# A change to a kernel

A Trainium2 kernel in Tile. Each change is traced through the code before it is run; then its result is given, and at the end why.

## The inputs

From the reference program:

~~~python
D_MODEL = 1024
BATCH = 1
SEQ = 512
DEPTH = 4
N_MIXERS = 3
N_MLA_LAYERS = (DEPTH + 2) // 3
N_SWA_LAYERS = (DEPTH + 1) // 3
N_FOX_LAYERS = DEPTH // 3
BLOCK = 128
NEG_INF = -1e30
RMS_EPS = 1e-6
LN_EPS = 1e-5
DEEPNORM_ALPHA = (2 * DEPTH) ** 0.25
DEEPNORM_BETA = (8 * DEPTH) ** -0.25
MLA_HEADS = 16
MLA_NOPE_DIM = 64
MLA_ROPE_DIM = 32
MLA_V_DIM = 64
MLA_Q_RANK = 384
MLA_KV_RANK = 256
ROPE_THETA = 10000.0
MLA_WIDTH = MLA_HEADS * MLA_V_DIM
MLA_IN = MLA_Q_RANK + MLA_KV_RANK + MLA_ROPE_DIM + MLA_WIDTH
SWA_Q_HEADS = 16
SWA_KV_HEADS = 4
SWA_GROUP = SWA_Q_HEADS // SWA_KV_HEADS
SWA_HEAD_DIM = 64
WINDOW = 128
SWA_WIDTH = SWA_Q_HEADS * SWA_HEAD_DIM
SWA_KV_WIDTH = SWA_KV_HEADS * SWA_HEAD_DIM
SWA_IN = 2 * SWA_WIDTH + 2 * SWA_KV_WIDTH
FOX_HEADS = 16
FOX_HEAD_DIM = 64
FOX_WIDTH = FOX_HEADS * FOX_HEAD_DIM
FOX_IN = 4 * FOX_WIDTH + FOX_HEADS
DEPTH_2 = 1
HEAD_DIM = 64
MIX_WIDTH = D_MODEL
GROUP_WIDTH = MIX_WIDTH // 4
CONV_WIDTH = 3
IDX_HEADS = 8
def setup_inputs(seed=0):
    out = dict(first_inputs(seed))
    for name, value in second_inputs(seed + 1).items():
        if name != "x":
            out[name + "_2"] = value
    return out
def setup_inputs(seed=0):
    import zlib
    import numpy as np
    out = dict(_drawn_inputs(seed))
    spreads = {}
    factors = {'mla_q_norm': 8.0, 'mla_kv_norm': 8.0, 'swa_sinks': 7.72, 'g_ple_2': 23.548}
    for name, (base, spread) in spreads.items():
        noise = np.random.default_rng([zlib.crc32(name.encode()), seed]).standard_normal(out[name].shape)
        drawn = base * np.exp(spread * noise) if base else spread * noise
        out[name] = jnp.asarray(drawn.astype(out[name].dtype))
    for name, factor in factors.items():
        out[name] = (out[name] * factor).astype(out[name].dtype)
    return out
~~~

## The kernel

This version passes the check below. Parts that the changes do not touch are left out, as marked.

~~~python
from contextlib import ExitStack
import numpy as np
import concourse.bass as bass
import concourse.tile as tile
from concourse import mybir
from concourse._compat import with_exitstack
F32 = mybir.dt.float32
R = mybir.dt.float32r
AF = mybir.ActivationFunctionType
ALU = mybir.AluOpType
PSUM = bass.MemoryType.PSUM
P, S, D, T = 128, 512, 1024, 4
ALPHA = 8.0 ** 0.25
NEG = -1e30
SWAP16 = [(i + 16) % 32 for i in range(32)]
BUFS = dict(x=4, act=8, wr=3, wh=8, wl=8, f=6, st=6)
PS_BUFS = dict(acc=3, s=2, t=2, o=1)
def _r12(a):
    m, e = np.frexp(a)
    return np.ldexp(np.round(m * 4096.0) / 4096.0, e)
def constants():
    c = {}
# ... lines 23 to 32 left out
    cos, sin = np.cos(ang).T, np.sin(ang).T
    c["c_cos"] = np.tile(np.concatenate([cos, cos]), (4, 1))
    c["c_sin"] = np.tile(np.concatenate([-sin, sin]), (4, 1))
    t = np.arange(S, dtype=np.float64)
    aq = np.zeros((16, 5, S))
# ... lines 38 to 44 left out
        aq[h] = np.stack([a0, a1, a - a0 - a1, np.full(S, sh), np.full(S, s8 - sh)])
# ... lines 46 to 52 left out
    win = np.repeat(np.array([2, 4, 8, 16]), 64)[:, None]
# ... lines 54 to 56 left out
class Act:
    def __init__(s, hi, lo, n):
        s.hi, s.lo, s.n = hi, lo, n
    def h(s, k):
        return s.hi[k // 4][:, k % 4]
    def l(s, k):
        return s.lo[k // 4][:, k % 4]
class Kern:
    def __init__(s, ctx, tc, I, C):
        s.tc, s.nc, s.I, s.C = tc, tc.nc, I, C
        s.ctx = ctx
        s.sb = ctx.enter_context(tc.tile_pool(name="sb", bufs=1))
        s.dram = ctx.enter_context(tc.tile_pool(name="dram", bufs=1, space=bass.MemoryType.DRAM))
        s.phase_pool, s.phase_tags = None, {}
        s.ps = ctx.enter_context(tc.tile_pool(name="ps", bufs=1, space=PSUM))
        nc = s.nc
        s.ident = s.const("c_ident")
        s.mask = s.const("c_mask")
        s.ones = s.sb.tile([P, P], F32, name="ones")
        nc.vector.memset(s.ones, 1.0)
        s.small = s.sb.tile([P, 8], F32, name="small")
# ... lines 78 to 81 left out
    def const(s, name, dt=F32):
        a = s.C[name]
        t = s.sb.tile(list(a.shape), dt, name=name)
        s.nc.sync.dma_start(t, a)
        return t
    def t(s, tag, shape, dt=F32, name=None):
        if tag in s.phase_tags:
            return s.phase_pool.tile(shape, dt, name=name or tag, tag=tag, bufs=s.phase_tags[tag])
        return s.sb.tile(shape, dt, name=name or tag, tag=tag, bufs=BUFS[tag])
    def phase(s, ctx, tags):
        s.phase_pool = ctx.enter_context(s.tc.tile_pool(name="ph", bufs=1, reuse_waits="tile"))
        s.phase_tags = tags
    def p(s, tag):
        return s.ps.tile([P, S], F32, name="ps_" + tag, tag="ps_" + tag, bufs=PS_BUFS[tag])
    def act(s, n):
        u = -(-n // 4)
        return Act([s.t("act", [P, 4, S], R) for _ in range(u)], [s.t("act", [P, 4, S], R) for _ in range(u)], n)
    def w(s, W, k0, kn, c0, cn, th="wh", tl="wl"):
        nc = s.nc
        raw = s.t("wr", [P, kn, cn])
        nc.sync.dma_start(raw, W[k0 * P:(k0 + kn) * P, c0:c0 + cn].rearrange("(k p) c -> p k c", p=P))
        h = s.t(th, [P, kn, cn], R)
        l = s.t(tl, [P, kn, cn], R) if isinstance(tl, str) else tl
        nc.scalar.copy(h, raw)
        nc.gpsimd.tensor_sub(l, raw, h.bitcast(F32))
        return h, l
    def mm3(s, out, lh, ll, rh, rl, first, last):
        mm = s.nc.tensor.matmul
        mm(out, lh, rh, start=first, stop=False)
        mm(out, lh, rl, start=False, stop=False)
        mm(out, ll, rh, start=False, stop=last)
    def proj(s, W, c0, m, a, n0=0, n1=S, tag="acc"):
        out = s.p(tag)
        for u in range(0, a.n, 4):
            kn = min(4, a.n - u)
            h, l = s.w(W, u, kn, c0, m)
            for k in range(kn):
                s.mm3(out[:m, n0:n1], h[:, k], l[:, k], a.h(u + k)[:, n0:n1], a.l(u + k)[:, n0:n1],
                      u + k == 0, u + k == a.n - 1)
        return out
    def split(s, src, hi, lo):
        s.nc.scalar.copy(hi, src)
        s.nc.vector.tensor_sub(lo, src, hi.bitcast(F32))
    def pair_split(s, ps, tiles):
        nc = s.nc
        for e, (hi, lo) in enumerate(tiles):
            src = ps[64 * e:64 * e + 64]
            nc.scalar.copy(hi[:64], src)
            nc.vector.tensor_sub(lo[:64], src, hi[:64].bitcast(F32))
    def to_T(s, x, t, a, grp=(0, 1)):
        nc = s.nc
        for g in grp:
            ps = s.p("t")
            for k in range(4):
                nc.tensor.transpose(ps[:, k * P:(k + 1) * P], x[:, (4 * g + k) * P:(4 * g + k + 1) * P], s.ident)
            v = ps.rearrange("p (k c) -> p k c", k=4)
            s.split(v, a.hi[g][:, :, t * P:(t + 1) * P], a.lo[g][:, :, t * P:(t + 1) * P])
    def bcast_row(s, row, tag):
        n = row.shape[-1]
        t = s.t(tag, [P, n])
        s.nc.sync.dma_start(t, bass.AP(tensor=row.tensor, offset=row.offset, ap=[[0, P], [1, n]]))
        return t
    def out_proj(s, W, o, evac, banks=None):
        for half in range(2):
            if half == 0:
                us = [s.w(W, k, 1, 0, 512) for k in range(o.n)]
            elif "hid" in s.phase_tags:
                us = [s.w(W, k, 1, 512, 512) for k in range(o.n)]
            elif "cq" in s.phase_tags:
                us = [s.w(W, k, 1, 512, 512, "qk", (["f"] * 6 + ["ptl"] * 2)[k]) for k in range(o.n)]
            else:
                lo = [s.t("v", [P, 2, S], R) for _ in range(o.n // 2)]
                us = [s.w(W, k, 1, 512, 512, "qk", lo[k // 2][:, k % 2:k % 2 + 1]) for k in range(o.n)]
            for t in range(T):
                out = s.p(banks[half][t] if banks else "acc")
                for k in range(o.n):
                    h, l = us[k]
                    c = slice(t * P, (t + 1) * P)
                    s.mm3(out, o.h(k)[:, c], o.l(k)[:, c], h[:, 0], l[:, 0], k == 0, k == o.n - 1)
                evac(t, half, out)
    def layer_end(s, W, o, li, g_next):
        nc = s.nc
        nxt = s.act(8)
        gn = s.bcast_row(g_next, "v") if g_next is not None else None
        g = s.bcast_row(s.I["ln_g"][li], "v")
        b = s.bcast_row(s.I["ln_b"][li], "v")
        stats = s.sb.tile([P, T, 2, 6], F32, name="stats", tag="stats", bufs=2)
        mv = s.sb.tile([P, T, 4], F32, name="mv", tag="mv", bufs=2)
        def evac(t, half, ps):
            x = s.x[t][:, half * 512:half * 512 + 512]
            nc.vector.scalar_tensor_tensor(x, x, ALPHA, ps, op0=ALU.mult, op1=ALU.add)
            nc.vector.bn_stats(stats[:, t, half], x)
            if half == 0:
                return
            nc.vector.bn_aggr(mv[:, t, 0:2], stats[:, t].rearrange("p a b -> p (a b)"))
            nc.vector.tensor_scalar_add(mv[:, t, 2:3], mv[:, t, 1:2], 1e-5)
            nc.gpsimd.tensor_tensor(mv[:, t, 3:4], mv[:, t, 2:3], s.small[:, 0:1], op=ALU.pow)
            x = s.x[t]
            nc.vector.tensor_scalar(x, x, mv[:, t, 0:1], mv[:, t, 3:4], op0=ALU.subtract, op1=ALU.mult)
            nc.vector.tensor_mul(x, x, g)
            nc.vector.tensor_add(x, x, b)
            if gn is None:
                s.to_T(x, t, nxt)
            else:
                s.rms_T(x, t, gn, nxt)
        s.out_proj(W, o, evac)
        return nxt
    def rms_T(s, x, t, g, a):
        nc = s.nc
        st = s.t("st", [P, 4])
        h = s.t("p", [P, D])
        nc.scalar.activation(h, x, AF.Square, accum_out=st[:, 0:1])
# ... lines 194 to 196 left out
        s.to_T(h, t, a)
    def stage_end(s, W, o, g_post, g_next, out_proj=None):
        nc = s.nc
        nxt = s.act(8)
        gp = s.bcast_row(g_post, "sel")
        gn = s.bcast_row(g_next, "sb")
        sts = [s.t("st", [P, 4]) for _ in range(T)]
        held = {}
        def evac(t, half, ps):
            st = sts[t]
            held[t, half] = ps
            scr = s.t("f", [P, S])
            nc.scalar.activation(scr, ps, AF.Square, accum_out=st[:, half:half + 1])
            if half == 0:
                return
            nc.vector.tensor_add(st[:, 2:3], st[:, 0:1], st[:, 1:2])
            nc.vector.tensor_scalar(st[:, 2:3], st[:, 2:3], 1.0 / D, 1e-6, op0=ALU.mult, op1=ALU.add)
            nc.gpsimd.tensor_tensor(st[:, 3:4], st[:, 2:3], s.small[:, 0:1], op=ALU.pow)
            for e in range(2):
                c = slice(e * 512, e * 512 + 512)
                y = s.t("f", [P, S])
                nc.vector.scalar_tensor_tensor(y, held[t, e], st[:, 3:4], gp[:, c], op0=ALU.mult, op1=ALU.mult)
                nc.vector.tensor_add(s.x[t][:, c], s.x[t][:, c], y)
            s.rms_T(s.x[t], t, gn, nxt)
        (out_proj or s.out_proj)(W, o, evac, (["acc", "acc", "acc", "o"], ["t", "t", "s", "s"]))
        return nxt
    def attend(s, s_mm, k0s, bias, scale, v, sink=None):
        nc = s.nc
        w = [(i + 1 - k0s[i]) * P for i in range(T)]
        off = [sum(w[:i]) for i in range(T)]
        sc = s.t("p", [P, sum(w)])
        st = s.t("st", [P, 6, T])
# ... lines 229 to 264 left out
        return o
    def join(s, og, e, o):
        nc = s.nc
        a = slice(64 * e, 64 * e + 64)
        nc.scalar.copy(og[a], o[64:])
        nc.vector.tensor_add(og[a], o[:64], og[a])
    def gated(s, p, og, Wg, c0, xT, oT):
        nc = s.nc
        ps = s.proj(Wg, c0 + p * P, P, xT)
        u = s.t("f", [P, S])
        nc.scalar.activation(u, ps, AF.Tanh, scale=0.5)
        nc.vector.scalar_tensor_tensor(u, u, 1.0, ps, op0=ALU.add, op1=ALU.mult)
        nc.vector.scalar_tensor_tensor(og, og, 0.5, u, op0=ALU.mult, op1=ALU.mult)
        s.split(og, oT.h(p), oT.l(p))
    def move(s, dst, src):
        s.nc.sync.dma_start(dst.bitcast(F32), src.bitcast(F32))
    def mla(s, j, li, xT, more):
        nc, I = s.nc, s.I
        Win, Wq, Wkv, Wo = I["mla_w_in"][j], I["mla_w_q_up"][j], I["mla_w_kv_up"][j], I["mla_w_out"][j]
        gq = s.t("gq", [P, 5])
        nc.sync.dma_start(gq[:, 0:3], I["mla_q_norm"][j].rearrange("(k p) -> p k", p=P))
        nc.sync.dma_start(gq[:, 3:5], I["mla_kv_norm"][j].rearrange("(k p) -> p k", p=P))
        cos = s.t("rope", [P, S], name="cos")
        sin = s.t("rope", [P, S], name="sin")
        nc.sync.dma_start(cos, s.C["c_cos"])
        nc.sync.dma_start(sin, s.C["c_sin"])
        cn = []
        for b0, n, tag in ((0, 3, "cq"), (3, 2, "ckv")):
            craw = []
            ssq = s.p("o")
            for b in range(n):
                c = s.t("f", [P, S])
                q = s.t("f", [P, S])
                for n0 in (0, 256):
                    ps = s.proj(Win, (b0 + b) * P, P, xT, n0, n0 + 256)
                    nc.vector.tensor_copy(c[:, n0:n0 + 256], ps[:, n0:n0 + 256])
                    nc.scalar.activation(q[:, n0:n0 + 256], ps[:, n0:n0 + 256], AF.Square)
                nc.tensor.matmul(ssq, s.ones, q, start=b == 0, stop=b == n - 1)
                craw.append(c)
            rs = s.t("f", [P, S])
            nc.scalar.activation(rs, ssq, AF.Ln, bias=s.small[:, 4:5], scale=1.0 / (n * P))
            nc.scalar.activation(rs, rs, AF.Exp, scale=-0.5)
            hi = s.t(tag, [P, n, S], R)
            lo = s.t(tag, [P, n, S], R)
# ... lines 309 to 313 left out
        cq, ckv = cn
        kr = s.proj(Win, 640, 32, xT)
        krt = s.t("kr", [64, S], R)
        krh, krl = krt[:32], krt[32:]
        s.rope(kr[:32], cos[:32], sin[:32], krh, krl, 32)
        oT = s.act(8)
        scale = 96.0 ** -0.5
        for g in range(4):
            q_us = [s.w_q(Wq, k, g) for k in range(3)]
            ps = s.p("acc")
            for k in range(3):
                h, l = q_us[k]
                s.mm3(ps, h[:, 256:384], l[:, 256:384], cq.h(k), cq.l(k), k == 0, k == 2)
            qrh = s.t("f", [P, S], R)
            qrl = s.t("f", [P, S], R)
            s.rope(ps, cos, sin, qrh, qrl, P)
            kv_us = [s.w_kv(Wkv, k, g) for k in range(2)]
            vt = [s.t("v", [P, T, 2, 2, 64], R) for _ in range(2)]
            for t in range(T):
                ps = s.p("acc")
                c = slice(t * P, (t + 1) * P)
                for k in range(2):
                    h, l = kv_us[k]
                    s.mm3(ps[:, :256], ckv.h(k)[:, c], ckv.l(k)[:, c], h[:, 256:512], l[:, 256:512], k == 0, k == 1)
                s.v_split(ps[:, :256], [v[:, t] for v in vt])
            for pr in range(2):
                c = slice(pr * P, (pr + 1) * P)
                qt = [(s.t("qk", [P, S], R), s.t("qk", [P, S], R)) for _ in range(2)]
                kt = [(s.t("qk", [P, S], R), s.t("qk", [P, S], R)) for _ in range(2)]
                ps = s.p("acc")
                for k in range(3):
                    h, l = q_us[k]
                    s.mm3(ps, h[:, c], l[:, c], cq.h(k), cq.l(k), k == 0, k == 2)
                s.pair_split(ps, qt)
                ps = s.p("acc")
                for k in range(2):
                    h, l = kv_us[k]
                    s.mm3(ps, h[:, c], l[:, c], ckv.h(k), ckv.l(k), k == 0, k == 1)
                s.pair_split(ps, kt)
                for e in range(2):
                    r = slice(64 * pr + 32 * e, 64 * pr + 32 * e + 32)
                    s.move(qt[e][0][64:96], qrh[r])
                    s.move(qt[e][1][64:96], qrl[r])
                    s.move(kt[e][0][64:96], krh)
                    s.move(kt[e][1][64:96], krl)
                og = s.t("f", [P, S], name="og")
                for e in range(2):
                    qh, ql = qt[e]
                    kh, kl = kt[e]
                    def s_mm(out, i, k0, qh=qh, ql=ql, kh=kh, kl=kl):
                        c, kk = slice(i * P, (i + 1) * P), slice(k0 * P, (i + 1) * P)
                        s.mm3(out, qh[:96, c], ql[:96, c], kh[:96, kk], kl[:96, kk], True, True)
                    o = s.attend(s_mm, [0] * T, s.causal, scale,
                                 s.vsel(vt[pr], e))
                    s.join(og, e, o)
                s.gated(2 * g + pr, og, Win, 672, xT, oT)
        return s.layer_end(Wo, oT, li, more)
    @staticmethod
    def vsel(v, e):
        return lambda j: v[:, j, e].rearrange("p a b -> p (a b)")
    def v_proj(s, W, c0, n, a, evac):
        kk = 2 if n <= 256 else 1
        us = [s.w(W, k, kk, c0, n) for k in range(0, a.n, kk)]
        for t in range(T):
            ps = s.p("acc")
            c = slice(t * P, (t + 1) * P)
            for k in range(a.n):
                h, l = us[k // kk]
                s.mm3(ps[:, :n], a.h(k)[:, c], a.l(k)[:, c], h[:, k % kk], l[:, k % kk], k == 0, k == a.n - 1)
            evac(t, ps)
    def swa(s, j, li, xT, more):
        nc, I = s.nc, s.I
        Win, Wo = I["swa_w_in"][j], I["swa_w_out"][j]
        win = s.t("cq", [P, 256], name="win")
        nc.sync.dma_start(win, s.C["c_win"])
        sinks = s.bcast_row(I["swa_sinks"][j], "st")
        aq = s.t("rope", [80, S], R)
        ak = s.t("rope", [5, S], R)
        for c, a, n in (("c_aq", aq, 80), ("c_ak", ak, 5)):
            f = s.t("f", [n, S])
            nc.sync.dma_start(f, s.C[c])
            nc.scalar.copy(a, f)
        vt = [s.t("v", [P, T, 2, 2, 64], R) for _ in range(2)]
        s.v_proj(Win, 1280, 256, xT, lambda t, ps: s.v_split(ps, [v[:, t] for v in vt]))
        oT = s.act(8)
        for kp in range(2):
            kt = [(s.t("qk", [P, S], R), s.t("qk", [P, S], R)) for _ in range(2)]
            ps = s.proj(Win, 1024 + kp * P, P, xT)
            s.pair_split(ps, kt)
            for e in range(2):
                s.move(kt[e][0][64:69], ak)
            for pr in range(4):
                p = 4 * kp + pr
                kh, kl = kt[pr // 2]
                qt = [(s.t("qk", [P, S], R), s.t("qk", [P, S], R)) for _ in range(2)]
                ps = s.proj(Win, p * P, P, xT)
                s.pair_split(ps, qt)
                og = s.t("f", [P, S], name="og")
                for e in range(2):
                    hd = 2 * p + e
                    qh, ql = qt[e]
                    s.move(qh[64:69], aq[5 * hd:5 * hd + 5])
                    def s_mm(out, i, k0, qh=qh, ql=ql, kh=kh, kl=kl):
                        s.qk_mm(out, i, k0, qh, ql, kh, kl, 69)
                    o = s.attend(s_mm, [0, 0, 1, 2], lambda i: win[:, 128:] if i == 0 else win, 0.125,
                                 s.vsel(vt[kp], pr // 2), sink=sinks[:, hd:hd + 1])
                    s.join(og, e, o)
                s.gated(p, og, Win, 1536, xT, oT)
        return s.layer_end(Wo, oT, li, more)
    def qk_mm(s, out, i, k0, qh, ql, kh, kl, rows):
        mm = s.nc.tensor.matmul
        c, kk = slice(i * P, (i + 1) * P), slice(k0 * P, (i + 1) * P)
        mm(out, qh[:rows, c], kh[:rows, kk], start=True, stop=False)
        mm(out, qh[:64, c], kl[:64, kk], start=False, stop=False)
        mm(out, ql[:64, c], kh[:64, kk], start=False, stop=True)
    def fox(s, j, li, xT, more):
        nc, I = s.nc, s.I
        Win, Wo = I["fox_w_in"][j], I["fox_w_out"][j]
        tri = s.t("cq", [P, 896], name="tri")
        nc.sync.dma_start(tri, s.C["c_tri"])
        bf = s.bcast_row(I["fox_b_f"][j], "st")
        z = s.t("kr", [P, 4, T, 16], name="z")
        def vtiles():
            return [s.t("v", [P, T, 2, 2, 64], R) for _ in range(2)]
        def evac3(t, ps):
            s.v_split(ps, [v[:, t] for v in vt])
            nc.vector.tensor_add(z[:, 0, t], ps[:, 256:272], bf)
        vt = vtiles()
        s.v_proj(Win, 2816, 272, xT, evac3)
        nc.scalar.activation(z[:, 1], z[:, 0], AF.Abs)
        nc.scalar.activation(z[:, 1], z[:, 1], AF.Exp, scale=-1.0)
        nc.scalar.activation(z[:, 1], z[:, 1], AF.Ln, bias=s.small[:, 5:6])
        nc.vector.tensor_scalar_min(z[:, 2], z[:, 0], 0.0)
        nc.vector.tensor_sub(z[:, 2], z[:, 2], z[:, 1])
        ps = s.p("o")
        for k in range(T):
            nc.tensor.matmul(ps[:16], z[:, 2, k], tri[:, 384 - k * P:896 - k * P], start=k == 0, stop=k == T - 1)
        c8 = s.t("f", [16, S])
        nc.scalar.mul(c8, ps[:16], 8.0)
        qa = s.t("rope", [P, S], R)
        ka = s.t("rope", [P, S], R)
        nc.vector.memset(qa.bitcast(F32), 1.0)
        nc.vector.memset(ka.bitcast(F32), 1.0)
        nc.scalar.copy(qa[0:16], c8)
        nc.vector.tensor_sub(qa[32:48], c8, qa[0:16].bitcast(F32))
        nc.scalar.mul(ka[64:80], qa[0:16].bitcast(F32), -1.0)
        nc.scalar.mul(ka[96:112], qa[32:48].bitcast(F32), -1.0)
        oT = s.act(8)
        for g in (3, 0, 1, 2):
            if g != 3:
                vt = vtiles()
                s.v_proj(Win, 2048 + 256 * g, 256, xT, lambda t, ps: s.v_split(ps, [v[:, t] for v in vt]))
            for pr in range(2):
                p = 2 * g + pr
                qt = [(s.t("qk", [P, S], R), s.t("qk", [P, S], R)) for _ in range(2)]
                ps = s.proj(Win, p * P, P, xT)
                s.pair_split(ps, qt)
                kt = [(s.t("qk", [P, S], R), s.t("qk", [P, S], R)) for _ in range(2)]
                ps = s.proj(Win, 1024 + p * P, P, xT)
                s.pair_split(ps, kt)
                og = s.t("f", [P, S], name="og")
                for e in range(2):
                    hd = 2 * p + e
                    qh, ql = qt[e]
                    kh, kl = kt[e]
                    s.move(qh[64:68], qa[hd::32])
                    s.move(kh[64:68], ka[hd::32])
                    def s_mm(out, i, k0, qh=qh, ql=ql, kh=kh, kl=kl):
                        s.qk_mm(out, i, k0, qh, ql, kh, kl, 68)
                    o = s.attend(s_mm, [0] * T, s.causal, 0.125, s.vsel(vt[pr], e))
                    s.join(og, e, o)
                s.gated(p, og, Win, 3088, xT, oT)
        return s.layer_end(Wo, oT, li, more)
    def causal(s, i):
        return s.mask[:, 384 - i * P:512]
    def v_split(s, ps, vts):
        nc = s.nc
        for a, v in enumerate(vts):
            src = ps[:, a * P:(a + 1) * P].rearrange("p (a b) -> p a b", a=2)
            nc.scalar.copy(v[:, :, 0], src)
            nc.vector.tensor_sub(v[:, :, 1], src, v[:, :, 0].bitcast(F32))
    def rope(s, ps, cos, sin, hi, lo, n):
        nc = s.nc
        a = s.t("f", [P, S])
        b = s.t("f", [P, S])
        nc.vector.tensor_mul(a[:n], ps, cos)
        nc.vector.stream_shuffle(b[:n], ps, SWAP16)
        nc.vector.tensor_mul(b[:n], b[:n], sin)
        nc.vector.tensor_add(a[:n], a[:n], b[:n])
        s.split(a[:n], hi, lo)
    def w_q(s, W, k, g):
        nc = s.nc
        raw = s.t("wr", [P, 4, 96])
        nc.sync.dma_start(raw, W[k * P:(k + 1) * P, g * 384:(g + 1) * 384].rearrange("k (h c) -> k h c", c=96))
        h = s.t("wh", [P, 384], R)
        l = s.t("wl", [P, 384], R)
        for d0, d1, c0, c1 in ((0, 256, 0, 64), (256, 384, 64, 96)):
            hv = h[:, d0:d1].rearrange("p (h c) -> p h c", h=4)
            lv = l[:, d0:d1].rearrange("p (h c) -> p h c", h=4)
            nc.scalar.copy(hv, raw[:, :, c0:c1])
            nc.gpsimd.tensor_sub(lv, raw[:, :, c0:c1], hv.bitcast(F32))
        return h, l
    def w_kv(s, W, k, g):
        nc = s.nc
        raw = s.t("wr", [P, 4, 2, 64])
        nc.sync.dma_start(raw, W[k * P:(k + 1) * P, g * 512:(g + 1) * 512].rearrange("k (h t c) -> k h t c", h=4, t=2))
        h = s.t("wh", [P, 512], R)
        l = s.t("wl", [P, 512], R)
        hv = h.rearrange("p (t h c) -> p h t c", t=2, h=4)
        lv = l.rearrange("p (t h c) -> p h t c", t=2, h=4)
        nc.scalar.copy(hv, raw)
        nc.gpsimd.tensor_sub(lv, raw, hv.bitcast(F32))
        return h, l
    def load_x(s, x, xT):
        for t in range(T):
            xt = s.t("x", [P, D])
            s.nc.sync.dma_start(xt, x[t * P:(t + 1) * P])
            s.x.append(xt)
            s.to_T(xt, t, xT)
    def rel_rows(s):
        nc = s.nc
        hot = s.t("p", [32, 640])
        nc.sync.dma_start(hot, s.C["c_hot"])
        tab = s.t("f", [32, 8])
        nc.sync.dma_start(tab, s.I["rel_bias_2"].rearrange("h b -> b h"))
        s.rel = s.dram.tile([8, 640], F32, name="rel")
        r = s.t("p", [8, 640])
        for c0 in (0, 320):
            ps = s.p("acc")
            nc.tensor.matmul(ps[:8, :320], tab, hot[:, c0:c0 + 320], start=True, stop=True)
            nc.scalar.mul(r[:, c0:c0 + 320], ps[:8, :320], 8.0)
        nc.sync.dma_start(s.rel, r)
# ... lines 546 to 549 left out
        ps = s.p("acc")
        nc.tensor.matmul(ps, s.flip, gt, start=True, stop=True)
# ... lines 552 to 554 left out
    def full_split(s, ps):
        h, l = s.t("qk", [P, S], R), s.t("qk", [P, S], R)
        s.split(ps, h, l)
        return h, l
# ... lines 559 to 617 left out
    def index(s, W, hT):
# ... lines 619 to 621 left out
        ps = s.proj(W, 2304, 72, hT)
# ... lines 623 to 656 left out
        return sc, off
    def rel_attention(s, W, cq, ck, cv, h0, hT, mix, mb, sel=None):
        nc = s.nc
        vt = [s.t("v", [P, T, 2, 2, 64], R) for _ in range(2)]
        s.v_proj(W, cv, 256, hT, lambda t, ps: s.v_split(ps, [v[:, t] for v in vt]))
        for pr in range(2):
# ... lines 663 to 665 left out
            for e in range(2):
# ... lines 667 to 669 left out
                if sel is not None:
# ... lines 671 to 675 left out
                    bias = lambda i, b=b, bb=bb: bb[:, off[i]:off[i] + (i + 1) * P] if i else b[:, 384:]
                def s_mm(out, i, k0, r=r):
                    c, kk = slice(i * P, (i + 1) * P), slice(k0 * P, (i + 1) * P)
                    s.mm3(out, qh[r, c], ql[r, c], kh[r, kk], kl[r, kk], True, True)
# ... lines 680 to 682 left out
    def mixers(s, hT):
        W = s.I["w_in_2"][0]
# ... lines 685 to 691 left out
    def ffn(s, hT):
        nc = s.nc
        W = s.I["w_gate_up_2"][0]
        n = 22
        us = [[s.t(g, [P, c, S], R) for g, c in (("act", 4), ("act", 4), ("hid", 4), ("hid", 4), ("hid", 4), ("hid2", 2))]
              for _ in range(2)]
        hid = Act(us[0], us[1], n)
        for m in range(n):
# ... lines 700 to 704 left out
            nc.vector.scalar_tensor_tensor(u, u, 0.5, pu, op0=ALU.mult, op1=ALU.mult)
            s.split(u, hid.h(m), hid.l(m))
        return s.stage_end(s.I["w_down_2"][0], hid, s.I["g_ffn_post_2"][0], s.I["g_ple_2"][0], s.long_proj)
    def long_proj(s, W, o, evac, banks):
        n1 = o.n - 8
        for half in range(2):
            ps = [s.p(g) for g in banks[half]]
            for k in range(n1):
                h, l = s.w(W, k, 1, half * 512, 512)
                for t in range(T):
                    c = slice(t * P, (t + 1) * P)
                    s.mm3(ps[t], o.h(k)[:, c], o.l(k)[:, c], h[:, 0], l[:, 0], k == 0, False)
            us = [s.w(W, k, 1, half * 512, 512) for k in range(n1, o.n)]
            for t in range(T):
                for k in range(n1, o.n):
                    h, l = us[k - n1]
                    c = slice(t * P, (t + 1) * P)
                    s.mm3(ps[t], o.h(k)[:, c], o.l(k)[:, c], h[:, 0], l[:, 0], False, k == o.n - 1)
                evac(t, half, ps[t])
    def ple(s, hT, out):
        nc = s.nc
        pT = Act([s.t("pT", [P, 2, S], R)], [s.t("pT", [P, 2, S], R)], 2)
# ... lines 727 to 734 left out
        W = s.I["w_ple_proj_2"][0]
        us = [[s.w(W, k, 1, half * 512, 512, "pw", "pw") for k in range(2)] for half in range(2)]
        def evac(t, half, ps):
            c = slice(half * 512, half * 512 + 512)
            tt = slice(t * P, (t + 1) * P)
            pp = s.p("s")
            for k in range(2):
                h, l = us[half][k]
                s.mm3(pp, pT.h(k)[:, tt], pT.l(k)[:, tt], h[:, 0], l[:, 0], k == 0, k == 1)
            u = s.t("f", [P, S])
            nc.scalar.activation(u, ps, AF.Tanh, scale=0.5)
            nc.vector.scalar_tensor_tensor(u, u, 1.0, pp, op0=ALU.add, op1=ALU.mult)
            nc.vector.scalar_tensor_tensor(s.x[t][:, c], u, 0.5, s.x[t][:, c], op0=ALU.mult, op1=ALU.add)
            nc.sync.dma_start(out[t * P:(t + 1) * P, c], s.x[t][:, c])
        s.out_proj(s.I["w_ple_gate_2"][0], hT, evac)
    def layer(s, i, xT, more):
        g = None if more else s.I["g_mix_pre_2"][0]
        return (s.mla, s.swa, s.fox)[i % 3](i // 3, i, xT, g)
    def run(s, x, out, layers=range(4), second=True):
        with ExitStack() as ctx:
            s.phase(ctx, PH1)
# ... lines 756 to 773 left out
        with ExitStack() as ctx:
            s.phase(ctx, PH4)
            s.ple(hT, out)
PH1 = dict(p=2, pth=2, ptl=2, v=3, qk=8, cq=2, ckv=2, rope=2, kr=1, gq=1)
PH2 = dict(p=2, pth=2, ptl=2, v=4, qk=8, rb=2, cw=2, pad=3, iw=1, sel=1, sb=1, m8=3, flip=1)
PH3 = dict(p=2, hid=6, hid2=2, sel=1, sb=1)
PH4 = dict(qk=8, v=4, pT=2, pw=8)
_INS = ["x", "ln_g", "ln_b", "mla_w_in", "mla_q_norm", "mla_w_q_up", "mla_kv_norm", "mla_w_kv_up", "mla_w_out",
        "swa_w_in", "swa_sinks", "swa_w_out", "fox_w_in", "fox_b_f", "fox_w_out", "p_2", "rel_bias_2",
        "g_mix_pre_2", "w_in_2", "conv_w_2", "pool_w_2", "pool_scale_2", "w_out_2", "g_mix_post_2", "g_ffn_pre_2",
        "w_gate_up_2", "w_down_2", "g_ffn_post_2", "g_ple_2", "w_ple_gate_2", "w_ple_proj_2"]
def kernel(**inputs):
# ... lines 786 to 789 left out
    def add(name, a, where):
        a = np.ascontiguousarray(a)
        arrays[f"in_{name}_dram"] = a
        where[name] = nc.dram_tensor(f"in_{name}_dram", a.shape, mybir.dt.from_np(a.dtype), kind="ExternalInput").ap()
# ... lines 794 to 797 left out
    out = nc.dram_tensor("out_0_dram", (1, S, D), F32, kind="ExternalOutput").ap()
# ... lines 799 to 803 left out
~~~

## The check

Each version is built for the chip and then run in the instruction-level simulator with its race detector on. The run must end, and the outputs must be finite and agree with the reference within bounds. A version can fail by a data race, a semaphore race, a deadlock, NaN or inf, wrong values, a read of memory that it has not written, or a refusal by the build. The simulator fills memory that was never written with NaN and refuses most reads of bytes that still belong to an earlier tile. Tile gives a tile its slot at its first write; tiles of one tag take their slots in the order in which the code first writes them, while other ready work may be reordered; a deadlock over slots is found when the kernel is built. The race detector takes semaphore waits and drains, with what follows from them, as order. Queue order serves between TensorE's matmuls and transposes, except in the row-tile case below; on another engine it does not order a compute instruction's write after an earlier compute instruction's read, whatever the distance. It also counts as data races, when nothing orders them, two engines on one PSUM bank and 32-partition quadrant, reads included; two matmuls from different row tiles of one tiling mode into one bank and quadrant; and two Pool instructions in which different Q7 cores both read or both write the same 16 partitions, the cores being counted from each operand's start partition. A wait on an engine's compute instruction covers its earlier compute instructions. Most reads of SBUF or PSUM bytes last written under another tensor's name are refused, padding included.

## Change 1, to the kernel above

~~~diff
--- before.py
+++ after.py
@@ -13,7 +13,7 @@
 ALPHA = 8.0 ** 0.25
 NEG = -1e30
 SWAP16 = [(i + 16) % 32 for i in range(32)]
-BUFS = dict(x=4, act=8, wr=3, wh=8, wl=8, f=6, st=6)
+BUFS = dict(x=4, act=8, wr=6, wh=6, wl=6, f=6, st=6)
 PS_BUFS = dict(acc=3, s=2, t=2, o=1)
 def _r12(a):
     m, e = np.frexp(a)
@@ -100,7 +100,7 @@
         nc = s.nc
         raw = s.t("wr", [P, kn, cn])
         nc.sync.dma_start(raw, W[k0 * P:(k0 + kn) * P, c0:c0 + cn].rearrange("(k p) c -> p k c", p=P))
-        h = s.t(th, [P, kn, cn], R)
+        h = s.t(th, [P, kn, cn], R) if isinstance(th, str) else th
         l = s.t(tl, [P, kn, cn], R) if isinstance(tl, str) else tl
         nc.scalar.copy(h, raw)
         nc.gpsimd.tensor_sub(l, raw, h.bitcast(F32))
@@ -110,15 +110,25 @@
         mm(out, lh, rh, start=first, stop=False)
         mm(out, lh, rl, start=False, stop=False)
         mm(out, ll, rh, start=False, stop=last)
-    def proj(s, W, c0, m, a, n0=0, n1=S, tag="acc"):
+    def proj(s, W, c0, m, a, tag="acc"):
         out = s.p(tag)
         for u in range(0, a.n, 4):
             kn = min(4, a.n - u)
             h, l = s.w(W, u, kn, c0, m)
             for k in range(kn):
-                s.mm3(out[:m, n0:n1], h[:, k], l[:, k], a.h(u + k)[:, n0:n1], a.l(u + k)[:, n0:n1],
-                      u + k == 0, u + k == a.n - 1)
+                s.mm3(out[:m], h[:, k], l[:, k], a.h(u + k), a.l(u + k), u + k == 0, u + k == a.n - 1)
         return out
+    def proj_halves(s, W, c0, m, a):
+        us = [s.w(W, u, 4, c0, m) for u in range(0, a.n, 4)]
+        outs = []
+        for n0 in (0, 256):
+            out = s.p("acc")
+            for k in range(a.n):
+                h, l = us[k // 4]
+                s.mm3(out[:m, :256], h[:, k % 4], l[:, k % 4], a.h(k)[:, n0:n0 + 256], a.l(k)[:, n0:n0 + 256],
+                      k == 0, k == a.n - 1)
+            outs.append(out[:m, :256])
+        return outs
     def split(s, src, hi, lo):
         s.nc.scalar.copy(hi, src)
         s.nc.vector.tensor_sub(lo, src, hi.bitcast(F32))
@@ -141,17 +151,21 @@
         t = s.t(tag, [P, n])
         s.nc.sync.dma_start(t, bass.AP(tensor=row.tensor, offset=row.offset, ap=[[0, P], [1, n]]))
         return t
+    def out_units(s, W, n, half):
+        c0 = half * 512
+        if "hid" in s.phase_tags:
+            return [s.w(W, k, 1, c0, 512) for k in range(n)]
+        if half == 0:
+            ph, pl = s.t("p", [P, 2, S], R), s.t("p", [P, 2, S], R)
+            return ([s.w(W, k, 1, c0, 512) for k in range(n - 2)]
+                    + [s.w(W, n - 2 + i, 1, c0, 512, ph[:, i:i + 1], pl[:, i:i + 1]) for i in range(2)])
+        if "cq" in s.phase_tags:
+            return [s.w(W, k, 1, c0, 512, "qk", (["qk"] * 6 + ["pth", "ptl"])[k]) for k in range(n)]
+        lo = [s.t("v", [P, 2, S], R) for _ in range(n // 2)]
+        return [s.w(W, k, 1, c0, 512, "qk", lo[k // 2][:, k % 2:k % 2 + 1]) for k in range(n)]
     def out_proj(s, W, o, evac, banks=None):
         for half in range(2):
-            if half == 0:
-                us = [s.w(W, k, 1, 0, 512) for k in range(o.n)]
-            elif "hid" in s.phase_tags:
-                us = [s.w(W, k, 1, 512, 512) for k in range(o.n)]
-            elif "cq" in s.phase_tags:
-                us = [s.w(W, k, 1, 512, 512, "qk", (["f"] * 6 + ["ptl"] * 2)[k]) for k in range(o.n)]
-            else:
-                lo = [s.t("v", [P, 2, S], R) for _ in range(o.n // 2)]
-                us = [s.w(W, k, 1, 512, 512, "qk", lo[k // 2][:, k % 2:k % 2 + 1]) for k in range(o.n)]
+            us = s.out_units(W, o.n, half)
             for t in range(T):
                 out = s.p(banks[half][t] if banks else "acc")
                 for k in range(o.n):
@@ -162,9 +176,13 @@
     def layer_end(s, W, o, li, g_next):
         nc = s.nc
         nxt = s.act(8)
-        gn = s.bcast_row(g_next, "v") if g_next is not None else None
-        g = s.bcast_row(s.I["ln_g"][li], "v")
-        b = s.bcast_row(s.I["ln_b"][li], "v")
+        gn = s.bcast_row(g_next, "cq") if g_next is not None else None
+        g = s.bcast_row(s.I["ln_g"][li], "cq")
+        b = s.bcast_row(s.I["ln_b"][li], "ckv")
+        if not s.x:
+            s.x = [s.t("x", [P, D]) for _ in range(T)]
+            for t in range(T):
+                nc.sync.dma_start(s.x[t], s.x_src[t * P:(t + 1) * P])
         stats = s.sb.tile([P, T, 2, 6], F32, name="stats", tag="stats", bufs=2)
         mv = s.sb.tile([P, T, 4], F32, name="mv", tag="mv", bufs=2)
         def evac(t, half, ps):
@@ -278,8 +296,10 @@
         s.split(og, oT.h(p), oT.l(p))
     def move(s, dst, src):
         s.nc.sync.dma_start(dst.bitcast(F32), src.bitcast(F32))
-    def mla(s, j, li, xT, more):
+    def mla(s, j, li, xT, g_next):
         nc, I = s.nc, s.I
+        if s.x:
+            s.spill_x()
         Win, Wq, Wkv, Wo = I["mla_w_in"][j], I["mla_w_q_up"][j], I["mla_w_kv_up"][j], I["mla_w_out"][j]
         gq = s.t("gq", [P, 5])
         nc.sync.dma_start(gq[:, 0:3], I["mla_q_norm"][j].rearrange("(k p) -> p k", p=P))
@@ -295,10 +315,14 @@
             for b in range(n):
                 c = s.t("f", [P, S])
                 q = s.t("f", [P, S])
-                for n0 in (0, 256):
-                    ps = s.proj(Win, (b0 + b) * P, P, xT, n0, n0 + 256)
-                    nc.vector.tensor_copy(c[:, n0:n0 + 256], ps[:, n0:n0 + 256])
-                    nc.scalar.activation(q[:, n0:n0 + 256], ps[:, n0:n0 + 256], AF.Square)
+                if b0:
+                    halves = [s.proj(Win, (b0 + b) * P, P, xT)]
+                else:
+                    halves = s.proj_halves(Win, (b0 + b) * P, P, xT)
+                w = S // len(halves)
+                for i, ps in enumerate(halves):
+                    nc.vector.tensor_copy(c[:, i * w:(i + 1) * w], ps)
+                    nc.scalar.activation(q[:, i * w:(i + 1) * w], ps, AF.Square)
                 nc.tensor.matmul(ssq, s.ones, q, start=b == 0, stop=b == n - 1)
                 craw.append(c)
             rs = s.t("f", [P, S])
@@ -318,56 +342,77 @@
         s.rope(kr[:32], cos[:32], sin[:32], krh, krl, 32)
         oT = s.act(8)
         scale = 96.0 ** -0.5
-        for g in range(4):
-            q_us = [s.w_q(Wq, k, g) for k in range(3)]
+        G = {}
+        def prep(p):
+            g, pr = divmod(p, 2)
+            if pr == 0:
+                q_us = [s.w_q(Wq, k, g) for k in range(3)]
+                ps = s.p("acc")
+                for k in range(3):
+                    h, l = q_us[k]
+                    s.mm3(ps, h[:, 256:384], l[:, 256:384], cq.h(k), cq.l(k), k == 0, k == 2)
+                qrh = s.t("f", [P, S], R)
+                qrl = s.t("f", [P, S], R)
+                s.rope(ps, cos, sin, qrh, qrl, P)
+                kv_us = [s.w_kv(Wkv, k, g) for k in range(2)]
+                vt = [s.t("x", [P, T, 2, 2, 64], R, name="v") for _ in range(2)]
+                for t in range(T):
+                    ps = s.p("acc")
+                    c = slice(t * P, (t + 1) * P)
+                    for k in range(2):
+                        h, l = kv_us[k]
+                        s.mm3(ps[:, :256], ckv.h(k)[:, c], ckv.l(k)[:, c], h[:, 256:512], l[:, 256:512],
+                              k == 0, k == 1)
+                    s.v_split(ps[:, :256], [v[:, t] for v in vt])
+                G[g] = q_us, kv_us, vt, qrh, qrl
+            q_us, kv_us, vt, qrh, qrl = G[g]
+            c = slice(pr * P, (pr + 1) * P)
+            qt = [(s.t("qk", [P, S], R), s.t("qk", [P, S], R)) for _ in range(2)]
+            kt = [(s.t("qk", [P, S], R), s.t("qk", [P, S], R)) for _ in range(2)]
             ps = s.p("acc")
             for k in range(3):
                 h, l = q_us[k]
-                s.mm3(ps, h[:, 256:384], l[:, 256:384], cq.h(k), cq.l(k), k == 0, k == 2)
-            qrh = s.t("f", [P, S], R)
-            qrl = s.t("f", [P, S], R)
-            s.rope(ps, cos, sin, qrh, qrl, P)
-            kv_us = [s.w_kv(Wkv, k, g) for k in range(2)]
-            vt = [s.t("v", [P, T, 2, 2, 64], R) for _ in range(2)]
-            for t in range(T):
-                ps = s.p("acc")
-                c = slice(t * P, (t + 1) * P)
-                for k in range(2):
-                    h, l = kv_us[k]
-                    s.mm3(ps[:, :256], ckv.h(k)[:, c], ckv.l(k)[:, c], h[:, 256:512], l[:, 256:512], k == 0, k == 1)
-                s.v_split(ps[:, :256], [v[:, t] for v in vt])
-            for pr in range(2):
-                c = slice(pr * P, (pr + 1) * P)
-                qt = [(s.t("qk", [P, S], R), s.t("qk", [P, S], R)) for _ in range(2)]
-                kt = [(s.t("qk", [P, S], R), s.t("qk", [P, S], R)) for _ in range(2)]
-                ps = s.p("acc")
-                for k in range(3):
-                    h, l = q_us[k]
-                    s.mm3(ps, h[:, c], l[:, c], cq.h(k), cq.l(k), k == 0, k == 2)
-                s.pair_split(ps, qt)
-                ps = s.p("acc")
-                for k in range(2):
-                    h, l = kv_us[k]
-                    s.mm3(ps, h[:, c], l[:, c], ckv.h(k), ckv.l(k), k == 0, k == 1)
-                s.pair_split(ps, kt)
-                for e in range(2):
-                    r = slice(64 * pr + 32 * e, 64 * pr + 32 * e + 32)
-                    s.move(qt[e][0][64:96], qrh[r])
-                    s.move(qt[e][1][64:96], qrl[r])
-                    s.move(kt[e][0][64:96], krh)
-                    s.move(kt[e][1][64:96], krl)
-                og = s.t("f", [P, S], name="og")
-                for e in range(2):
-                    qh, ql = qt[e]
-                    kh, kl = kt[e]
-                    def s_mm(out, i, k0, qh=qh, ql=ql, kh=kh, kl=kl):
-                        c, kk = slice(i * P, (i + 1) * P), slice(k0 * P, (i + 1) * P)
-                        s.mm3(out, qh[:96, c], ql[:96, c], kh[:96, kk], kl[:96, kk], True, True)
-                    o = s.attend(s_mm, [0] * T, s.causal, scale,
-                                 s.vsel(vt[pr], e))
-                    s.join(og, e, o)
-                s.gated(2 * g + pr, og, Win, 672, xT, oT)
-        return s.layer_end(Wo, oT, li, more)
+                s.mm3(ps, h[:, c], l[:, c], cq.h(k), cq.l(k), k == 0, k == 2)
+            s.pair_split(ps, qt)
+            ps = s.p("acc")
+            for k in range(2):
+                h, l = kv_us[k]
+                s.mm3(ps, h[:, c], l[:, c], ckv.h(k), ckv.l(k), k == 0, k == 1)
+            s.pair_split(ps, kt)
+            for e in range(2):
+                r = slice(64 * pr + 32 * e, 64 * pr + 32 * e + 32)
+                s.move(qt[e][0][64:96], qrh[r])
+                s.move(qt[e][1][64:96], qrl[r])
+                s.move(kt[e][0][64:96], krh)
+                s.move(kt[e][1][64:96], krl)
+            return qt, kt, vt[pr]
+        def head(d, p, e):
+            qt, kt, v = d
+            (qh, ql), (kh, kl) = qt[e], kt[e]
+            def s_mm(out, i, k0):
+                c, kk = slice(i * P, (i + 1) * P), slice(k0 * P, (i + 1) * P)
+                s.mm3(out, qh[:96, c], ql[:96, c], kh[:96, kk], kl[:96, kk], True, True)
+            return s.attend(s_mm, [0] * T, s.causal, scale, s.vsel(v, e))
+        s.pairs(range(8), prep, head, Win, 672, xT, oT)
+        return s.layer_end(Wo, oT, li, g_next)
+    def pairs(s, order, prep, head, Wg, g0, xT, oT):
+        order = list(order)
+        d = prep(order[0])
+        for a, p in enumerate(order):
+            og = s.t("f", [P, S], name="og")
+            s.join(og, 0, head(d, p, 0))
+            nd = prep(order[a + 1]) if a + 1 < len(order) else None
+            s.join(og, 1, head(d, p, 1))
+            s.gated(p, og, Wg, g0, xT, oT)
+            d = nd
+    def causal(s, i):
+        return s.mask[:, 384 - i * P:512]
+    def v_split(s, ps, vts):
+        nc = s.nc
+        for a, v in enumerate(vts):
+            src = ps[:, a * P:(a + 1) * P].rearrange("p (a b) -> p a b", a=2)
+            nc.scalar.copy(v[:, :, 0], src)
+            nc.vector.tensor_sub(v[:, :, 1], src, v[:, :, 0].bitcast(F32))
     @staticmethod
     def vsel(v, e):
         return lambda j: v[:, j, e].rearrange("p a b -> p (a b)")
@@ -381,60 +426,58 @@
                 h, l = us[k // kk]
                 s.mm3(ps[:, :n], a.h(k)[:, c], a.l(k)[:, c], h[:, k % kk], l[:, k % kk], k == 0, k == a.n - 1)
             evac(t, ps)
-    def swa(s, j, li, xT, more):
+    def swa(s, j, li, xT, g_next):
         nc, I = s.nc, s.I
         Win, Wo = I["swa_w_in"][j], I["swa_w_out"][j]
-        win = s.t("cq", [P, 256], name="win")
+        win = s.t("rope", [P, 256], name="win")
         nc.sync.dma_start(win, s.C["c_win"])
-        sinks = s.bcast_row(I["swa_sinks"][j], "st")
-        aq = s.t("rope", [80, S], R)
-        ak = s.t("rope", [5, S], R)
-        for c, a, n in (("c_aq", aq, 80), ("c_ak", ak, 5)):
-            f = s.t("f", [n, S])
-            nc.sync.dma_start(f, s.C[c])
-            nc.scalar.copy(a, f)
-        vt = [s.t("v", [P, T, 2, 2, 64], R) for _ in range(2)]
+        sinks = s.bcast_row(I["swa_sinks"][j], "gq")
+        al = s.t("rope", [P, S], R)
+        f = s.t("f", [P, S])
+        nc.sync.dma_start(f[0:80], s.C["c_aq"])
+        nc.sync.dma_start(f[96:101], s.C["c_ak"])
+        nc.scalar.copy(al[0:80], f[0:80])
+        nc.scalar.copy(al[96:101], f[96:101])
+        vt = [s.t(g, [P, T, 2, 2, 64], R, name="v") for g in ("ckv", "cq")]
         s.v_proj(Win, 1280, 256, xT, lambda t, ps: s.v_split(ps, [v[:, t] for v in vt]))
         oT = s.act(8)
-        for kp in range(2):
-            kt = [(s.t("qk", [P, S], R), s.t("qk", [P, S], R)) for _ in range(2)]
-            ps = s.proj(Win, 1024 + kp * P, P, xT)
-            s.pair_split(ps, kt)
+        K = {}
+        def prep(p):
+            kp, pr = divmod(p, 4)
+            if pr == 0:
+                K[kp] = [(s.t("qk", [P, S], R), s.t("qk", [P, S], R)) for _ in range(2)]
+                s.pair_split(s.proj(Win, 1024 + kp * P, P, xT), K[kp])
+                for e in range(2):
+                    s.move(K[kp][e][0][64:69], al[96:101])
+            qt = [(s.t("qk", [P, S], R), s.t("qk", [P, S], R)) for _ in range(2)]
+            s.pair_split(s.proj(Win, p * P, P, xT), qt)
             for e in range(2):
-                s.move(kt[e][0][64:69], ak)
-            for pr in range(4):
-                p = 4 * kp + pr
-                kh, kl = kt[pr // 2]
-                qt = [(s.t("qk", [P, S], R), s.t("qk", [P, S], R)) for _ in range(2)]
-                ps = s.proj(Win, p * P, P, xT)
-                s.pair_split(ps, qt)
-                og = s.t("f", [P, S], name="og")
-                for e in range(2):
-                    hd = 2 * p + e
-                    qh, ql = qt[e]
-                    s.move(qh[64:69], aq[5 * hd:5 * hd + 5])
-                    def s_mm(out, i, k0, qh=qh, ql=ql, kh=kh, kl=kl):
-                        s.qk_mm(out, i, k0, qh, ql, kh, kl, 69)
-                    o = s.attend(s_mm, [0, 0, 1, 2], lambda i: win[:, 128:] if i == 0 else win, 0.125,
-                                 s.vsel(vt[kp], pr // 2), sink=sinks[:, hd:hd + 1])
-                    s.join(og, e, o)
-                s.gated(p, og, Win, 1536, xT, oT)
-        return s.layer_end(Wo, oT, li, more)
+                hd = 2 * p + e
+                s.move(qt[e][0][64:69], al[5 * hd:5 * hd + 5])
+            return qt, K[kp][pr // 2]
+        def head(d, p, e):
+            (qh, ql), (kh, kl) = d[0][e], d[1]
+            hd = 2 * p + e
+            return s.attend(lambda out, i, k0: s.qk_mm(out, i, k0, qh, ql, kh, kl, 69), [0, 0, 1, 2],
+                            lambda i: win[:, 128:] if i == 0 else win, 0.125, s.vsel(vt[p // 4], (p % 4) // 2),
+                            sink=sinks[:, hd:hd + 1])
+        s.pairs(range(8), prep, head, Win, 1536, xT, oT)
+        return s.layer_end(Wo, oT, li, g_next)
     def qk_mm(s, out, i, k0, qh, ql, kh, kl, rows):
         mm = s.nc.tensor.matmul
         c, kk = slice(i * P, (i + 1) * P), slice(k0 * P, (i + 1) * P)
         mm(out, qh[:rows, c], kh[:rows, kk], start=True, stop=False)
         mm(out, qh[:64, c], kl[:64, kk], start=False, stop=False)
         mm(out, ql[:64, c], kh[:64, kk], start=False, stop=True)
-    def fox(s, j, li, xT, more):
+    def fox(s, j, li, xT, g_next):
         nc, I = s.nc, s.I
         Win, Wo = I["fox_w_in"][j], I["fox_w_out"][j]
-        tri = s.t("cq", [P, 896], name="tri")
+        tri = s.t("p", [P, 896], name="tri")
         nc.sync.dma_start(tri, s.C["c_tri"])
-        bf = s.bcast_row(I["fox_b_f"][j], "st")
+        bf = s.bcast_row(I["fox_b_f"][j], "gq")
         z = s.t("kr", [P, 4, T, 16], name="z")
         def vtiles():
-            return [s.t("v", [P, T, 2, 2, 64], R) for _ in range(2)]
+            return [s.t(g, [P, T, 2, 2, 64], R, name="v") for g in ("ckv", "cq")]
         def evac3(t, ps):
             s.v_split(ps, [v[:, t] for v in vt])
             nc.vector.tensor_add(z[:, 0, t], ps[:, 256:272], bf)
@@ -459,39 +502,27 @@
         nc.scalar.mul(ka[64:80], qa[0:16].bitcast(F32), -1.0)
         nc.scalar.mul(ka[96:112], qa[32:48].bitcast(F32), -1.0)
         oT = s.act(8)
-        for g in (3, 0, 1, 2):
-            if g != 3:
-                vt = vtiles()
+        V = {3: vt}
+        def prep(p):
+            g, pr = divmod(p, 2)
+            if g not in V:
+                vt = V[g] = vtiles()
                 s.v_proj(Win, 2048 + 256 * g, 256, xT, lambda t, ps: s.v_split(ps, [v[:, t] for v in vt]))
-            for pr in range(2):
-                p = 2 * g + pr
-                qt = [(s.t("qk", [P, S], R), s.t("qk", [P, S], R)) for _ in range(2)]
-                ps = s.proj(Win, p * P, P, xT)
-                s.pair_split(ps, qt)
-                kt = [(s.t("qk", [P, S], R), s.t("qk", [P, S], R)) for _ in range(2)]
-                ps = s.proj(Win, 1024 + p * P, P, xT)
-                s.pair_split(ps, kt)
-                og = s.t("f", [P, S], name="og")
-                for e in range(2):
-                    hd = 2 * p + e
-                    qh, ql = qt[e]
-                    kh, kl = kt[e]
-                    s.move(qh[64:68], qa[hd::32])
-                    s.move(kh[64:68], ka[hd::32])
-                    def s_mm(out, i, k0, qh=qh, ql=ql, kh=kh, kl=kl):
-                        s.qk_mm(out, i, k0, qh, ql, kh, kl, 68)
-                    o = s.attend(s_mm, [0] * T, s.causal, 0.125, s.vsel(vt[pr], e))
-                    s.join(og, e, o)
-                s.gated(p, og, Win, 3088, xT, oT)
-        return s.layer_end(Wo, oT, li, more)
-    def causal(s, i):
-        return s.mask[:, 384 - i * P:512]
-    def v_split(s, ps, vts):
-        nc = s.nc
-        for a, v in enumerate(vts):
-            src = ps[:, a * P:(a + 1) * P].rearrange("p (a b) -> p a b", a=2)
-            nc.scalar.copy(v[:, :, 0], src)
-            nc.vector.tensor_sub(v[:, :, 1], src, v[:, :, 0].bitcast(F32))
+            qt = [(s.t("qk", [P, S], R), s.t("qk", [P, S], R)) for _ in range(2)]
+            s.pair_split(s.proj(Win, p * P, P, xT), qt)
+            kt = [(s.t("qk", [P, S], R), s.t("qk", [P, S], R)) for _ in range(2)]
+            s.pair_split(s.proj(Win, 1024 + p * P, P, xT), kt)
+            for e in range(2):
+                hd = 2 * p + e
+                s.move(qt[e][0][64:68], qa[hd::32])
+                s.move(kt[e][0][64:68], ka[hd::32])
+            return qt, kt, V[g][pr]
+        def head(d, p, e):
+            (qh, ql), (kh, kl) = d[0][e], d[1][e]
+            return s.attend(lambda out, i, k0: s.qk_mm(out, i, k0, qh, ql, kh, kl, 68), [0] * T, s.causal, 0.125,
+                            s.vsel(d[2], e))
+        s.pairs([6, 7, 0, 1, 2, 3, 4, 5], prep, head, Win, 3088, xT, oT)
+        return s.layer_end(Wo, oT, li, g_next)
     def rope(s, ps, cos, sin, hi, lo, n):
         nc = s.nc
         a = s.t("f", [P, S])
@@ -528,8 +559,13 @@
         for t in range(T):
             xt = s.t("x", [P, D])
             s.nc.sync.dma_start(xt, x[t * P:(t + 1) * P])
-            s.x.append(xt)
             s.to_T(xt, t, xT)
+        s.x_src = x
+    def spill_x(s):
+        s.x_src = s.dram.tile([S, D], F32, name="x_dram")
+        for t in range(T):
+            s.nc.sync.dma_start(s.x_src[t * P:(t + 1) * P], s.x[t])
+        s.x = []
     def rel_rows(s):
         nc = s.nc
         hot = s.t("p", [32, 640])
@@ -706,7 +742,7 @@
             s.split(u, hid.h(m), hid.l(m))
         return s.stage_end(s.I["w_down_2"][0], hid, s.I["g_ffn_post_2"][0], s.I["g_ple_2"][0], s.long_proj)
     def long_proj(s, W, o, evac, banks):
-        n1 = o.n - 8
+        n1 = o.n - 6
         for half in range(2):
             ps = [s.p(g) for g in banks[half]]
             for k in range(n1):
@@ -774,10 +810,10 @@
         with ExitStack() as ctx:
             s.phase(ctx, PH4)
             s.ple(hT, out)
-PH1 = dict(p=2, pth=2, ptl=2, v=3, qk=8, cq=2, ckv=2, rope=2, kr=1, gq=1)
+PH1 = dict(p=2, pth=2, ptl=2, qk=14, cq=2, ckv=2, rope=2, kr=1, gq=1)
 PH2 = dict(p=2, pth=2, ptl=2, v=4, qk=8, rb=2, cw=2, pad=3, iw=1, sel=1, sb=1, m8=3, flip=1)
 PH3 = dict(p=2, hid=6, hid2=2, sel=1, sb=1)
-PH4 = dict(qk=8, v=4, pT=2, pw=8)
+PH4 = dict(p=2, qk=8, v=4, pT=2, pw=8)
 _INS = ["x", "ln_g", "ln_b", "mla_w_in", "mla_q_norm", "mla_w_q_up", "mla_kv_norm", "mla_w_kv_up", "mla_w_out",
         "swa_w_in", "swa_sinks", "swa_w_out", "fox_w_in", "fox_b_f", "fox_w_out", "p_2", "rel_bias_2",
         "g_mix_pre_2", "w_in_2", "conv_w_2", "pool_w_2", "pool_scale_2", "w_out_2", "g_mix_post_2", "g_ffn_pre_2",
~~~

### Trace

1. The diff, hunk by hunk.
 - `BUFS`: `wr` 3→6, `wh` 8→6, `wl` 8→6.
 - `w`: `th` may now be a tile slice.
 - `proj` loses `n0`, `n1`; new `proj_halves` holds two units and writes columns 0..255 of two `acc` banks.
 - `out_units`: half 0 takes six `wh`/`wl` pairs plus two `p` tiles; half 1 in PH1 takes 14 `qk`, one `pth`, one `ptl`.
 - `layer_end`: rows move from `v` to `cq`/`ckv`; `s.x` is reloaded from `s.x_src` if empty.
 - `mla`: `spill_x`, `prep`/`head`, V tiles in tag `x`. New `pairs` driver.
 - `swa`: `win` and `al` in `rope`, `sinks` in `gq`, V in `ckv`/`cq`.
 - `fox`: `tri` in `p`, `bf` in `gq`, V in `ckv`/`cq`, pairs order 6,7,0..5.
 - `load_x`/`spill_x`: `x_src` and a DRAM tile `x_dram`.
 - `long_proj`: `n1 = o.n - 6`. PH1: `v` gone, `qk` 14. PH4: `p=2`.

2. Space. The largest `wr`/`wh`/`wl` tile is 512 fp32, 2 KiB: +6 −4 −4 = −2 KiB everywhere. PH1 drops three 4 KiB `v` slots (−12) and adds six 2 KiB `qk` slots (+12). `gq` grows from 20 to 64 bytes. PH4 gains two 4 KiB `p` slots and no others, in a phase with few tags. PH1 shrinks by about 2 KiB, so no shortage appears there.

3. `proj_halves`: for `a.n` = 8 it holds two units (`wh` 2 of 6) and two `acc` banks of 3. The outputs are `out[:m, :256]`, and the copies go to `c[:, i*w:(i+1)*w]` with w = 256. For `b0` = 3 there is one half, w = 512, and the list holds a full `[P, S]` tile. Shapes agree.

4. MLA `qk` slots. `prep` writes 8 tiles. `pairs` runs `head(d, p, 0)`, whose end frees the four tiles of e = 0, then `prep` for the next pair: 4 + 8 = 12 of 14. Does the last trip differ? There `nd` is None, so only 4 are live. It closes.

5. MLA `wh`. `prep(0)` takes 3 (`w_q`) + 2 (`w_kv`) = 5, held until `prep(1)`. At a = 1, `prep(2)` takes five again, then `s.gated(p, og, ...)` calls `proj`, which holds one unit at a time: 5 + 1 = 6 of 6. Exactly full, and the second unit of `proj` follows the matmuls of the first. At p = 7 none are held. No cycle.

6. MLA `f`. At a = 1, `og` is live while `prep(2)` takes `qrh`, `qrl` and the two tiles of `rope`, whose `b` is last read before `qrh` is first written: 4 of 6 at most. Before `prep(2)`, the old `qrh`/`qrl` had their last read in the moves of `prep(1)`. Whether `attend` uses `f` is in left-out lines.

7. Tag `x` in MLA. Two V tiles per group, and the next group's two are written before `head(1, 1)` reads the old: 4 of 4. In layer 0 the loaded `xt` tiles are last read by `to_T`. In layer 3 `spill_x` copies the four `s.x` tiles to `x_dram` before any V write, and `s.x = []`. In `layer_end` the four new tiles come after the last head. The reload reads `x_dram` rows written by the four stores, which Tile tracks as a tile. Does the reload read the right rows? Both loops use `t * P:(t + 1) * P`; yes.

8. `out_units`. Half 0 with n = 8: six units in `wh`/`wl` (6 of 6) and units 6 and 7 in slices `ph[:, i:i + 1]`, shape [P, 1, 512], matching `raw`. `p` has 2 slots, both used; `rms_T`'s `p` tile comes only in half 1, after the last half-0 matmul. Half 1 in PH1: 8 `h` + 6 `l` = 14 `qk`, then `pth` and `ptl`. The heads are finished by then. It closes.

9. `layer_end` rows: `gn` and `g` fill `cq` (2), `b` one `ckv`; each is 4 KiB, within 6 and 4 KiB. The MLA `cq`/`ckv` tiles are last read in `prep(7)` and `prep(6)`, before the first row load in code order. The SWA and FoX V tiles also end with the last head.

10. SWA. `rope` holds `win` and `al`, 2 of 2. `al[0:80]` and `al[96:101]` are written from `f[0:80]` and `f[96:101]`, which the two loads wrote; the moves read only those rows. Start partitions are 0 and 96. `qk` at `prep(4)`: two of K[0], two of `qt`, four of K[1], four new = 12 of 14. `v_proj` with n = 256 has `kk` = 2, so four units. Clean.

11. FoX and `wh`. The call `s.v_proj(Win, 2816, 272, xT, evac3)` lies between hunks and is untouched. In `v_proj`, `kk = 2 if n <= 256 else 1` gives `kk` = 1 for 272. Then `us = [s.w(W, k, kk, c0, n) for k in range(0, a.n, kk)]` writes 8 units, k = 0..7, each with one `wh` and one `wl` by default. How long does unit 0 live? The loop `for t in range(T)` reads `us[k // kk]` = `us[0]` at t = 0, 1, 2 and again at t = 3. Units 0..5 take all six `wh` slots. Unit 6's `nc.scalar.copy(h, raw)` is a first write in tag `wh`, and needs one of units 0..5 to be released, hence its t = 3 matmuls done. Before the change there were 8 slots for exactly 8 units.

12. Can reordering rescue it? The t = 0 group ends with k = 6 and 7, which need units 6 and 7. The t = 3 group needs a fourth `acc` bank; `PS_BUFS` gives `acc=3`, and the banks of t = 0, 1, 2 are released only after `evac3` of a completed group. Every completed group needs unit 6. So unit 6 waits for t = 3, t = 3 waits for an `acc` slot, that slot waits for the t = 0 group (or t = 1 or 2), and each of these waits for unit 6. The cycle holds in any order of ready work. `wl` has the same six slots and closes a second cycle.

13. Is that path run? `layers=range(4)` and `[i % 3]` send i = 2 to `fox`, and `v_proj` is its first large step. The lines that decide the cycle are all printed; `xT.n` is 8 from `nxt = s.act(8)`.

14. Remaining places. `long_proj` with n = 22: n1 = 16, final list of 6 units, 6 of 6, and `stop` falls at k = 21. The FoX `tri` in `p` is one of 2 and ends before any head. FoX V pairs: 2 of 2 in each of `ckv` and `cq` at a group change. `ffn`'s and `index`'s other `proj` arguments are partly left out; the printed `index` call passes no `n0`.

15. Weighing. Steps 2 to 10 and 14 show the new layouts fitting, several exactly. Step 11 is certain on every schedule: eight held weight units against six slots, with the rescue blocked by three `acc` banks. A slot cycle is found while the kernel is built, before any value, race or uninitialised read can show in the simulator. The forecast is a deadlock in FoX's 272-column V projection.

Verdict before the run: it deadlocks (chance of passing: 3 in 100).

### Result

The version deadlocked.

~~~text
DeadlockException: Deadlock detected!
Tile cos_9047 (needed by I-9049, InstDMACopy from kernel.py::309) is waiting for a slot of tag 'rope' of pool 'ph' (bufs=2); all of that tag's slots are held by rope_5929, rope_5930.
Tile gq_9044 (needed by I-9045, InstDMACopy from kernel.py::305) is waiting for a slot of tag 'gq' (without tag= or offset=, a tile's tag is its name) of pool 'ph' (bufs=1); all of that tag's slots are held by gq_5744.
Tile wh_5787 (needed by I-5789, InstTensorCopy from kernel.py::105) is waiting for a slot of tag 'wh' (without tag= or offset=, a tile's tag is its name) of pool 'sb' (bufs=6); all of that tag's slots are held by wh_5751, wh_5757, wh_5763, wh_5769, wh_5775, wh_5781.
Tile wr_6114 (needed by I-6115, InstDMACopy from kernel.py::102) is waiting for a slot of tag 'wr' (without tag= or offset=, a tile's tag is its name) of pool 'sb' (bufs=6); all of that tag's slots are held by wr_5785, wr_5791, wr_5946, wr_5964, wr_5991, wr_6009.
Tile ps_acc_5887 (needed by I-5888, InstMatmult from kernel.py::110) is waiting for a slot of tag 'ps_acc' (without tag= or offset=, a tile's tag is its name) of pool 'ps' (bufs=3); all of that tag's slots are held by ps_acc_5797, ps_acc_5827, ps_acc_5857.
If the tiles on a line above must be live at the same time, raise bufs= for their tag or give some of them another tag.
  line 835, in kernel: with tile.TileContext(nc) as tc, ExitStack() as ctx:
~~~

## Trying a fix

Steps 11 and 12 found it. `wh_5787` is the seventh unit of the 272-column `v_proj`; `wh_5751` to `wh_5781` are units 0 to 5. `ps_acc_5887` is the t = 3 bank behind `ps_acc_5797`, `ps_acc_5827`, `ps_acc_5857`. The `rope`, `gq` and `wr` lines follow.

~~~diff
--- before.py
+++ after.py
@@ -419,5 +419,5 @@
     def v_proj(s, W, c0, n, a, evac):
         kk = 2 if n <= 256 else 1
-        us = [s.w(W, k, kk, c0, n) for k in range(0, a.n, kk)]
+        us = [s.w(W, k, kk, c0, n, *(("wh", "wl") if k // kk < 6 else ("qk", "qk"))) for k in range(0, a.n, kk)]
         for t in range(T):
             ps = s.p("acc")
~~~

Units 6 and 7 put `h` and `l` in four of PH1's 14 `qk` slots, so `wh` and `wl` hold six each and all four groups can finish. FoX's first `prep` adds eight, 12 at most. A 272-column tile fits a 512-column slot, so space is unchanged. Calls with n = 256 hold four units and keep their tags. The risk left is a later fault in left-out lines, such as the use of `f` in `attend` or positional arguments to `proj`. Chance of passing: 82 in 100.

The patched version passed the check.

The run confirms that sixteen slots for eight `h` and `l` pairs end the deadlock and that no second fault follows; the patched version was not run on a chip. The patch cures the fault for the check and keeps `wh=6, wl=6`. It gives up four free `qk` slots during that projection: these weights wait for slots that SWA's second `out_proj` half fills. No other printed call needs mending. The left-out lines feared in the forecast raised nothing.

## Why change 1 failed

The deciding rule, that a tag's slots must cover the tiles live together unless the last reader of one can run before the next is written, comes from the code and the message. Before the change, eight slots for eight units protected this call: unit 7 had its own slot, so the t = 0 group could finish and give back its bank without any weight being released.

On a chip. The build stops while the instructions are being ordered, so no program exists and nothing reaches a chip.

The trace in hindsight. Steps 11 and 12 decided it, and they hold.
Step 6 stands as far as the printed code goes: at a = 1 `prep(2)` is called, the old `qrh` and `qrl` are done, and the count is 4 at most; what `attend` takes is in left-out lines.
Step 9 is false where it has `ckv` last read in `prep(6)`: every `prep` reads `ckv.h(k)` and `ckv.l(k)` for `kt`, so the last read is in `prep(7)`, still before the row loads.
Steps 7 and 14 each count one V tile too many: the first V tile of a group is last read by the heads of the group's first pair, before the `prep` of the next group. So MLA needs three of the four `x` slots there, and FoX needs one of two in `ckv` and two of two in `cq`.
Step 12's second cycle, for `wl`, is not named in the message; by the code the count is the same.
The patched version keeps every slot count of the change, so its pass settles the doubts of steps 4 to 10 for the simulator.

To carry over. When a tag shared by a helper loses slots, recount the tiles that every caller of that helper holds at once, including a branch such as `kk = 1` in an untouched function, and check whether the PSUM banks let the last reader run first.
